# A change to a kernel

A Trainium2 kernel in raw Bass. Each change is traced through the code before it is run; then its result is given, and at the end why.

## The inputs

From the reference program:

~~~python
D_MODEL = 1024
BATCH = 1
SEQ = 512
DEPTH = 1
PLE_DIM = 256
D_MIX = D_MODEL
CONV_WIDTH = D_MIX // 2
CONV_HEADS = 8
POOL_WIDTH = D_MIX - CONV_WIDTH
POOL_WINDOWS = (2, 4, 8, 16)
POOL_GROUP = POOL_WIDTH // len(POOL_WINDOWS)
IN_PROJ_WIDTH = 3 * CONV_WIDTH + POOL_WIDTH
CONV_K = 3
PEER_HEADS = 8
PEER_QDIM = 256
PEER_HALF = PEER_QDIM // 2
N_KEYS = 128
N_EXPERTS = N_KEYS * N_KEYS
PEER_TOPK = 16
TOKEN_BLOCK = 128
EPS = 1e-6
DEPTH_2 = 2
CTX_LEN = 256
GRID_W = 64
N_MIXERS = 3
ROPE_BASE = 10000.0
BLOCK = 128
A_HEADS = 16
A_KV_HEADS = 4
A_GROUP = A_HEADS // A_KV_HEADS
A_HEAD_DIM = D_MODEL // A_HEADS
A_WIDTH = A_HEADS * A_HEAD_DIM
A_KV_WIDTH = A_KV_HEADS * A_HEAD_DIM
A_IN = 2 * A_WIDTH + 2 * A_KV_WIDTH
WINDOW = 128
B_HEADS = 16
B_NOPE = 64
B_ROPE = 32
B_V = 64
B_Q_LORA = D_MODEL // 2
B_KV_LORA = D_MODEL // 4
B_WIDTH = B_HEADS * B_V
B_IN = B_Q_LORA + B_KV_LORA + B_ROPE + B_WIDTH
C_INNER = 2 * D_MODEL
C_HEAD_DIM = 64
C_HEADS = C_INNER // C_HEAD_DIM
def setup_inputs(seed=0):
    out = dict(first_inputs(seed))
    for name, value in second_inputs(seed + 1).items():
        if name != "x":
            out[name + "_2"] = value
    return out
def setup_inputs(seed=0):
    import zlib
    import numpy as np
    out = dict(_drawn_inputs(seed))
    spreads = {}
    factors = {'g_ple': 7.696,
     'ctx_2': 3.675,
     'ada_b_2': 7.697,
     'norm_g_2': 8.0,
     'a_sink_2': 8.0,
     'b_q_norm_2': 8.0,
     'b_w_uq_2': 3.58,
     'b_kv_norm_2': 8.0}
    for name, (base, spread) in spreads.items():
        noise = np.random.default_rng([zlib.crc32(name.encode()), seed]).standard_normal(out[name].shape)
        drawn = base * np.exp(spread * noise) if base else spread * noise
        out[name] = __import__('jax').numpy.asarray(drawn.astype(out[name].dtype))
    for name, factor in factors.items():
        out[name] = (out[name] * factor).astype(out[name].dtype)
    return out
~~~

## The kernel

This version passes the check below. Parts that the changes do not touch are left out, as marked.

~~~python
import math
from collections import Counter
import numpy as np
import concourse.bass as bass
from concourse import mybir
from concourse.alu_op_type import AluOpType as ALU
# ... lines 7 to 12 stand in the diff
T = 512
NT = T // P
C = 256
TC = T + C
D = 1024
KC = D // P
EPS = 1e-6
POOL_WINDOWS = (2, 4, 8, 16)
PAD = max(POOL_WINDOWS) // 2
HEADS, TOPK, KEYS = 8, 16, 128
# ... lines 23 to 36 stand in the diff
BLOCK = 8
QUAD = 4
QUADS = N // QUAD
A_SCALE = 64 ** -0.5
B_SCALE = 96 ** -0.5
WINDOW = 128
MASKED = -1e30
SBUF_AT = 16512
# ... lines 45 to 48 left out
CONSTANTS = dict(ident=P, rot_a=P, rot_b=P, iota=P, mask=3 * P, cos_a=T, sin_a=T, cos_b=T, sin_b=T)
def columns(parts):
    at, out = 0, {}
# ... lines 52 to 75 left out
class Signals:
    def __init__(self, nc, known):
        self.nc, self.known = nc, known
        self.sems, self.count, self.value = {}, Counter(), {}
# ... lines 80 to 83 left out
    def tick(self, name, key, by=1):
        assert (name, key) not in self.value, (name, key)
        self.count[name] += by
        self.value[name, key] = self.count[name]
        return self.sem(name), by
    def at(self, name, key):
        value = self.known[name, key] if self.known else 1
        return self.sem(name), value
def write(nc, d, known):
    s = Signals(nc, known)
    tick, at = s.tick, s.at
    nc.alloc_sbuf_tensor("fence", [P, 92 * T], F32)
    arena = nc.alloc_sbuf_tensor_at("arena", [P, 92 * T], F32, offset=SBUF_AT)
    def area(first, *shape):
        flat = arena[:, first * T:first * T + math.prod(shape)]
        if len(shape) == 2:
            return flat.rearrange("p (a b) -> p a b", b=shape[1])
        if len(shape) == 3:
            return flat.rearrange("p (a b c) -> p a b c", b=shape[1], c=shape[2])
        return flat
    def columns_at(first, n):
        return arena[:, first:first + n]
    def rounded(name, first, *shape):
        return nc.alloc_sbuf_tensor_at(name, [P, *shape], F32R, offset=SBUF_AT + first * T * 4)[
            tuple(slice(None) for _ in range(len(shape) + 1))]
# ... lines 109 to 114 left out
    hh, hl = rounded("hidden_high", 38, DOWN_RING, N), rounded("hidden_low", 41, DOWN_RING, N)
    wh = [rounded(f"weights{i}_high", 64 + 4 * i, KC, P) for i in range(2)]
    wl = [rounded(f"weights{i}_low", 66 + 4 * i, KC, P) for i in range(2)]
    vec = nc.alloc_sbuf_tensor("vec", [P, N_VEC], F32)
    con = nc.alloc_sbuf_tensor("con", [P, N_CON], F32)
    ones = nc.alloc_sbuf_tensor("ones", [P, P], F32)
    eps = nc.alloc_sbuf_tensor("eps", [P, 2], F32)
    ada = nc.alloc_sbuf_tensor("ada", [P, 2, 3, KC, 2], F32)
    rstd = nc.alloc_sbuf_tensor("rstd", [P, T], F32)
    squares = [nc.alloc_sbuf_tensor(f"square{i}", [P, T], F32) for i in range(SQUARE_RING)]
    gathered = nc.alloc_sbuf_tensor("gathered", [P, T], F32)[:, :]
    fin_gain = nc.alloc_sbuf_tensor("fin_gain", [P, KC], F32)
    small = nc.alloc_sbuf_tensor("small", [P, 16, 8], F32)
    far_sink = nc.alloc_sbuf_tensor("far_sink", [P, 16], F32)
    psum = nc.alloc_psum_tensor("psum", [P, 8 * T], F32)
    bank = [psum[:, b * T:(b + 1) * T] for b in range(8)]
# ... lines 131 to 133 left out
    def K(name, rows=slice(0, P)):
# ... lines 135 to 137 left out
    win = [columns_at(first * T, T + 2 * PAD) for first in (41, 43)]
    pool_w, sub_keys, inv_count = area(80, 4, P), area(85, 16, KEYS), area(76, 4, T)
    pooled = area(72, 4, T)
    mix = area(24, KC, T)
    q = area(32, 16, T)
    idx = [area(82, NT, ENTRIES), area(83, NT, ENTRIES)]
    gate = area(84, NT, ENTRIES)
# ... lines 145 to 162 stand in the diff
    stage = [area(24, KEYS, STAGE), area(32, KEYS, STAGE)]
    iota = K("iota")
    hidden = area(10, HID_RING, N)
    weight = area(24, 2 * STAGES, BLOCK * STAGE)
    ada_w = [area(8 + 2 * j, D) for j in range(ADA_RING)]
    cond = area(12, 2, D)
# ... lines 169 to 171 left out
    choice_f, chosen, row_act, row_w = (columns_at(91 * T + i * P, P) for i in range(4))
# ... lines 173 to 180 left out
    v_rows = [area(36, TC), columns_at(36 * T + TC, TC)]
    a_go = area(76, KC, TC)
    tmp = area(90, T)
    qr = [columns_at(8 * T + c * TC, TC) for c in range(5)] + [columns_at(72 * T + c * TC, TC) for c in range(2)] + [
        columns_at(88 * T, TC)]
    prob = [columns_at(first * T, 641) for first in (36, 38, 46, 90)]
# ... lines 187 to 199 left out
    wq_at = (slice(0, 96), slice(96, 224))
    wq_v = [w[:, 0:896].rearrange("p (k n) -> p k n", n=224) for w in pair_w]
    wk_v = [w[:, 896:1152].rearrange("p (k n) -> p k n", n=128) for w in pair_w]
    b_prob = [columns_at(44 * T, TC), columns_at(44 * T + TC, TC), columns_at(60 * T, TC)]
    b_probt = [[area(first + 3 * half, TC // P, 2 * P) for half in range(2)] for first in (64, 10)]
    rope_rows = (slice(64, 96), slice(32, 64))
    head_rows = (slice(0, 96), slice(0, P))
# ... lines 207 to 222 left out
    def gain_of(name, c):
        of = {"mix": "g_mix", "ffn": "g_ffn", "ple": "g_ple", "final": "g_final", "out": "final_g", "b_cq": "q_norm",
              "b_ckv_x": "kv_norm", "b_ckv_ctx": "kv_norm"}
        if name in of:
            return V(of[name], c)
        if name == "a_x":
            return fin_gain[:, c:c + 1]
        layer, j = "ab".index(name[0]), int(name.endswith("ctx"))
# ... lines 231 to 240 left out
    def a_job(j):
        i, rest = divmod(j, 2 * (TC // P))
        return i, rest % 2, rest // 2
    def b_job(j):
        pair, rest = divmod(j, 2 * NT)
# ... lines 246 to 261 left out
    ROWS = []
    for n in range(ENTRIES + ROW_LAG):
        ROWS += [("u", n)] * (n < ENTRIES) + [("v", n - ROW_LAG)] * (n >= ROW_LAG)
    ROW_STEPS = [("job", j) for j in range(JOBS)] + [("up", n) for n in range(1, KEYS - UNDER_ROUTER)] + [
        ("down", e) for e in range(KEYS)]
    ROWS_AT = {step: [] for step in ROW_STEPS}
    LAST_ROWS = KEYS - 4
    used = rest = 0
    for step in ROW_STEPS:
# ... lines 271 to 275 left out
        else:
            rest = rest or len(ROWS) - used
            more = (n + 1) * rest // LAST_ROWS - n * rest // LAST_ROWS if n < LAST_ROWS else 0
        ROWS_AT[step] = list(range(used, used + more))
# ... lines 280 to 286 left out
    for at_step, step in enumerate(ROW_STEPS):
# ... lines 288 to 295 left out
    def tensor(PE):
# ... lines 297 to 400 left out
        def up_unit(i):
            if i >= 4:
                PE.wait_ge(*at("gelued", i - 4))
# ... lines 404 to 408 left out
        def keys_of(job):
            t, heads = job // 2, range(job % 2 * 4, job % 2 * 4 + 4)
            for i in range(2):
# ... lines 412 to 416 left out
                for n, head in enumerate(heads):
                    last = PE.matmul(bank[job % 2 * 2 + i][:, n * KEYS:(n + 1) * KEYS],
                                     q[:, head * 2 + i, t * P:(t + 1) * P], sub_keys[:, head * 2 + i, :], start=True, stop=True)
                last.then_inc(*tick("keyed", (job, i)))
        for n in range(UNDER_ROUTER):
# ... lines 422 to 424 left out
            if n - 2 in JOB_UNIT[:JOBS - 1]:
                keys_of(JOB_UNIT.index(n - 2) + 1)
        def scatter(i):
# ... lines 428 to 432 left out
            elif i == 0:
                PE.wait_ge(*at("entered", 2))
            for j in range(QUAD):
                last = PE.matmul(bank[b][:, j * KEYS:(j + 1) * KEYS], hot1[:, b * QUAD + j, :],
                                 hot0[:, b * QUAD + j, :], start=True, stop=True)
            last.then_inc(*tick("scattered", i))
        up_unit(UNDER_ROUTER)
        PE.wait_ge(*at("gated", JOBS - 1))
        for a, src in enumerate((idx[0], idx[1], gate)):
            for t in range(PICKED // P, NT):
                last = PE.transpose(bank[a][:, t * P:(t + 1) * P], src[:, t, :], K("ident"))
            last.then_inc(*tick("turned", a))
        for n in range(1, KEYS - UNDER_ROUTER):
            up_unit(UNDER_ROUTER + n)
            for i in range(quads_before(n - 1), quads_before(n)):
                scatter(i)
        for e in range(KEYS):
            u = unit("down", e)
            w, r = u % 2, e % DOWN_RING
            PE.wait_ge(*at("weights", u))
            PE.wait_ge(*at("hidden_low", e))
            for n in range(KC):
                if e == 0 and n < 4:
                    PE.wait_ge(*at("staged", QUADS - 4 + n))
                elif e == 0:
                    PE.wait_ge(*at("gelued", KEYS - 8 + n))
# ... lines 459 to 488 left out
        def rope(key, dst, b, rows, rot):
            PE.matmul(bank[b][0:rows, 0:T], rot, dst[0:rows, 0:T], start=True, stop=True).then_inc(
                *tick("rotated", key))
# ... lines 492 to 593 left out
        def turn(key, j, probs, n):
            PE.wait_ge(*at("normed", (key, j)))
            if j:
                PE.wait_ge(*at("prob_t", (key, j - 1)))
            for b in range(n):
                last = PE.transpose(PT[:, b * P:(b + 1) * P], probs[j % PROBS][:, b * P:(b + 1) * P], K("ident"))
            last.then_inc(*tick("prob_turned", (key, j)))
        def a_weigh(i, piece):
# ... lines 602 to 608 left out
            for half in range(2):
# ... lines 610 to 619 left out
                else:
                    j = piece - 2
                    t0, t1 = max(0, j - 1), min(NT, j + 2)
                    cols = local[:, j * 3 * P + (t0 - j + 1) * P:j * 3 * P + (t1 - j + 1) * P]
# ... lines 624 to 743 left out
        def b_weigh(pair, two, piece):
# ... lines 745 to 748 left out
            for half in range(2):
                head = 2 * pair + half
# ... lines 751 to 755 left out
        for step in range(6):
# ... lines 757 to 782 left out
    def scalar(ACT):
        ACT.wait_ge(*at("filled", "eps"))
        def high_weights(u):
# ... lines 786 to 790 left out
            ACT.activation(wh[u % 2], slots[u % RING], AF.Copy).then_inc(*tick("weights_high", u))
# ... lines 792 to 798 left out
        def root(name):
            chunks, width, b = NORMS[name]
            ACT.wait_ge(*at("norm_sum", (name, chunks - 1)))
            bias = eps[:, 1:2] if name == "a_x" else eps[:, 0:1]
            scale = 1.0 / (EPS * chunks * P) if name == "final" else 1.0 / (chunks * P)
            ACT.activation(inverse[name][:, 0:width], bank[b][:, 0:width], AF.Sqrt, bias=bias, scale=scale).then_inc(
                *tick("rooted", name))
        def highs(name):
            for c in range(NORMS[name][0]):
                high = norm_parts(name)[0][:, c, :]
                ACT.wait_ge(*at("normed", (name, c)))
                if shift_of(name, c) is None:
                    ACT.activation(high, normed_at(name, c), AF.Copy).then_inc(*tick("high", (name, c)))
                else:
                    ACT.activation(high, normed_at(name, c), AF.Identity, bias=shift_of(name, c)).then_inc(
# ... lines 814 to 816 left out
        def high_part(name, k, src, high):
            ACT.activation(high, src, AF.Copy).then_inc(*tick("high", (name, k)))
# ... lines 819 to 827 left out
        for n in range(16):
# ... lines 829 to 834 left out
            if n % 2 == 0 and n < 12:
                ACT.wait_ge(*at("unit", u))
                ACT.activation(up[:, n, PAD:PAD + T] if n < 4 else z[:, (n - 4) // 2, :], bank[n % 4], AF.Copy).then_inc(
                    *tick(*taken(n)))
            if n % 2 == 0 and 6 <= n <= 12:
                c = (n - 6) // 2
                ACT.wait_ge(*at("z", c))
                ACT.activation(mix[:, c, :], z[:, c, :], AF.Copy, scale=V("conv_w", 4 + c)).then_inc(*tick("conv0", c))
        for g in range(4):
            ACT.wait_ge(*at("pool_sum", g))
            ACT.activation(mix[:, 4 + g, :], bank[4 + g], AF.Copy, scale=V("pool_scale", g)).then_inc(
# ... lines 846 to 862 left out
        for n in range(16):
# ... lines 864 to 866 left out
            if n % 2 == 0:
                ACT.wait_ge(*at("unit", u))
                ACT.activation(q[:, n, :], bank[n % 4], AF.Copy).then_inc(*tick("q_a", n))
        def one_hots(i):
# ... lines 871 to 874 left out
            for j in range(QUAD):
                t = PICKED + i * QUAD + j
                last = ACT.activation(hot1[:, b * QUAD + j, :], iota, AF.Square, bias=entry[1][:, t:t + 1], scale=-1.0)
            last.then_inc(*tick("distance", i))
            ACT.wait_ge(*at("distance", i))
            ACT.activation(group, group, AF.Relu, bias=ones[:, 0:1], scale=-1.0).then_inc(*tick("hot1_odd", i))
        def up_unit(i):
            u = unit("up", i)
            high_weights(u + 1)
            if i > UNDER_ROUTER:
# ... lines 885 to 894 stand in the diff
        for half in range(2):
# ... lines 896 to 904 stand in the diff
                ACT.wait_ge(*at("row_used", ROWS.index(("u", (g + 1) * GROUP - 1))))
                ACT.activation(part, part, AF.Gelu_apprx_tanh).then_inc(*tick("row_act", g))
# ... lines 907 to 913 stand in the diff
        def stage_gates(i):
            half, where = i // (STAGE // QUAD), i % (STAGE // QUAD)
            if where == 0 and half >= 2:
                ACT.wait_ge(*at(f"g_out{half % 2}", half - 2))
            ACT.wait_ge(*at("scattered", i))
            ACT.activation(stage[half % 2][:, :, where * QUAD:(where + 1) * QUAD],
                           bank[i % 4].rearrange("p (j k) -> p k j", j=QUAD), AF.Copy).then_inc(*tick("staged", i))
        def load_gates(block):
            if block >= 2:
                ACT.wait_ge(*at("weighted", (block - 1) * BLOCK - 1))
# ... lines 924 to 930 stand in the diff
            ACT.activation(entry[a][:, PICKED:T], bank[a][:, PICKED:T], AF.Copy).then_inc(*tick("entered", a))
        ACT.wait_ge(*at("entered", 1))
        for n in range(1, KEYS - UNDER_ROUTER):
            up_unit(UNDER_ROUTER + n)
            for i in range(quads_before(n - 1), quads_before(n)):
# ... lines 936 to 941 left out
        def hidden_high(e):
            if e >= DOWN_RING:
                ACT.wait_ge(*at("unit", unit("down", e - DOWN_RING)))
            ACT.wait_ge(*at("weighted", e))
            ACT.activation(hh[:, e % DOWN_RING, :], hidden[:, e % HID_RING, :], AF.Copy).then_inc(
# ... lines 947 to 993 left out
        for p in range(2):
# ... lines 995 to 998 left out
            ACT.activation(kt[:, p, 0:T], bank[(1, 5)[p]], AF.Copy).then_inc(*tick("kt", p))
        for p in range(2):
# ... lines 1001 to 1003 left out
            ACT.activation(v_rows[p][:, 0:T], bank[(2, 0)[p]], AF.Copy).then_inc(*tick("v_rows", p))
        def v_evict(p):
            ACT.wait_ge(*at("v_turned", p))
            ACT.activation(vt[:, :, p * P:(p + 1) * P], PT[:, 0:TC].rearrange("p (t v) -> p t v", v=P), AF.Copy).then_inc(
# ... lines 1008 to 1022 left out
        for i in range(8):
# ... lines 1024 to 1028 left out
            ACT.activation(qr[i][:, 0:T], bank[2 * (i % 4)], AF.Copy).then_inc(*tick("qr", i))
        ACT.activation(mask_r[:, 3 * P:4 * P], K("ident"), AF.Copy)
        ACT.activation(mask_r[:, 0:3 * P], K("mask"), AF.Copy).then_inc(*tick("mask_r", 0))
        def exponents(key, j, probs, lo, hi, scale, turned):
            sm = small[:, j % 16, :]
            ACT.wait_ge(*at("maxed", (key, j)))
            if turned >= 0:
                ACT.wait_ge(*at("prob_turned", (key, turned)))
            ACT.activation(probs[j % len(probs)][:, 0:hi - lo], SC[j % 2][:, lo:hi], AF.Exp, bias=sm[:, 1:2], scale=scale,
                           accum_out=sm[:, 2:3]).then_inc(*tick("exped", (key, j)))
# ... lines 1039 to 1097 left out
        for n in range(2):
# ... lines 1099 to 1102 left out
            ACT.activation(ckv[:, n, 0:T], bank[(0, 4)[n]], AF.Copy).then_inc(*tick("ckv", n))
# ... lines 1104 to 1109 left out
        for i in range(2):
            ACT.activation(kh[0][0:96, i, 0:T], bank[2][0:96, 0:T], AF.Copy).then_inc(*tick("kr_x", i))
        for n in range(4):
# ... lines 1113 to 1115 left out
            ACT.activation(cq[:, n, :], bank[B_BANKS[n]], AF.Copy).then_inc(*tick("cq", n))
# ... lines 1117 to 1139 left out
        for n in range(2 * (TC // P)):
            t, half = divmod(n, 2)
            ACT.wait_ge(*at("v_up", n))
            ACT.activation(vp[:, t, half * T:(half + 1) * T], bank[B_BANKS[n % 8]], AF.Copy).then_inc(*tick("vp", n))
        def project(pair, step):
            k, q = kh[pair % 2], qh[pair % 2]
            if step < 2:
                cols, n = (slice(0, T), T) if step == 0 else (slice(T, TC), C)
# ... lines 1148 to 1151 left out
                ACT.activation(k[64:P, 1, cols], bank[7][64:P, 0:n], AF.Copy).then_inc(*tick("k_head", (pair, step)))
            elif step % 2 == 0:
                i = step // 2 - 1
                ACT.wait_ge(*at("q_up", (pair, i)))
                ACT.activation(q[head_rows[i], i, :], bank[7][head_rows[i], :], AF.Copy).then_inc(*tick("qh", (pair, i)))
        def b_exponents(j):
            exponents("b", j, b_prob, 0, TC, B_SCALE, j - PROBS)
        def b_turn(j):
# ... lines 1160 to 1163 left out
            ACT.activation(b_probt[t // 2][half][:, :, t % 2 * P:(t % 2 + 1) * P],
                           PT[:, 0:TC].rearrange("p (n c) -> p n c", c=P), AF.Copy).then_inc(*tick("prob_t", ("b", j)))
        for step in range(6):
# ... lines 1167 to 1189 left out
    def vector(DVE):
        DVE.wait_ge(*at("vec_loaded", 0))
        def low_weights(u):
# ... lines 1193 to 1195 left out
            DVE.tensor_tensor(wl[u % 2], slots[u % RING], wh[u % 2].bitcast(F32), ALU.subtract).then_inc(
                *tick("weights", u))
        def invert(name):
            one = inverse[name][:, 0:NORMS[name][1]]
            DVE.wait_ge(*at("rooted", name))
            DVE.reciprocal(one, one).then_inc(*tick("rstd", name))
            DVE.wait_ge(*at("rstd", name))
        def normalise_chunk(name, c):
            DVE.scalar_tensor_tensor(normed_at(name, c), norm_src[name][:, c, :], gain_of(name, c),
                                     inverse[name][:, 0:NORMS[name][1]], ALU.mult, ALU.mult).then_inc(
                                         *tick("normed", (name, c)))
        def norm(name):
            def low_part(c):
# ... lines 1209 to 1211 left out
                DVE.scalar_tensor_tensor(low, normed_at(name, c), 0.0 if shift is None else shift, high.bitcast(F32),
                                         ALU.add, ALU.subtract).then_inc(*tick("low", (name, c)))
# ... lines 1214 to 1221 left out
        def low_part(name, k, src, high, low):
            DVE.wait_ge(*at("high", (name, k)))
            DVE.tensor_tensor(low, src, high.bitcast(F32), ALU.subtract).then_inc(*tick("low", (name, k)))
        def step(key, inst):
            inst.then_inc(*tick("step", key))
            DVE.wait_ge(*at("step", key))
        def modulate(u):
            for j in ADA_AT[u]:
                DVE.wait_ge(*at(f"ada{j % ADA_RING}_in", j))
                for i in range(2):
                    if j and i == 0:
                        DVE.wait_ge(*at("ada_used", (j - 1, 0)))
                    DVE.scalar_tensor_tensor(ada_w[j % ADA_RING] if i else spent, ada_w[j % ADA_RING], 1.0,
                                             cond[:, i, :], ALU.mult, ALU.mult,
                                             accum_out=ada_v[:, 2 * j + i:2 * j + i + 1]).then_inc(
# ... lines 1237 to 1241 left out
        for n in range(16):
# ... lines 1243 to 1249 left out
            elif n % 2 and n < 12:
# ... lines 1251 to 1253 left out
                DVE.tensor_tensor(z[:, c, :], bank[n % 4], z[:, c, :], ALU.mult).then_inc(*tick(*taken(n)))
            elif n >= 8 and n % 2 == 0:
# ... lines 1256 to 1258 left out
                step(("conv1", c), DVE.scalar_tensor_tensor(y[:, 1:T], z[:, c, 0:T - 1], V("conv_w", c), y[:, 1:T],
                                                            ALU.mult, ALU.add))
                DVE.scalar_tensor_tensor(y[:, 0:T - 1], z[:, c, 1:T], V("conv_w", 8 + c), y[:, 0:T - 1],
                                         ALU.mult, ALU.add).then_inc(*tick("conv2", c))
            if n >= 12:
# ... lines 1264 to 1266 left out
                DVE.tensor_tensor(mix[:, c, :], bank[n % 4], mix[:, c, :], ALU.mult).then_inc(*tick(*taken(n)))
# ... lines 1268 to 1271 left out
        for n in range(8):
# ... lines 1273 to 1276 left out
            DVE.tensor_tensor(h[:, n, :], bank[n % 4], h[:, n, :], ALU.add).then_inc(*tick("mixed_in", n))
# ... lines 1278 to 1280 left out
        norm("ffn")
        for n in range(16):
            u = unit("w_q", n)
            if n:
                low_weights(u + 1)
            modulate(u)
# ... lines 1287 to 1371 stand in the diff
            DVE.wait_ge(*at(f"row{j % ROW_RING}_in", j))
            if table == "u":
                if entry == 0:
                    DVE.wait_ge(*at("x_rows", 1))
                DVE.scalar_tensor_tensor(one, one, 1.0, x_rows, ALU.mult, ALU.mult,
                                         accum_out=row_act[:, entry:entry + 1]).then_inc(*tick("row_used", j))
                return
            group = slice(entry, entry + GROUP)
            if entry % GROUP == 0:
                if entry == 0:
                    DVE.wait_ge(*at("gated", 1))
                DVE.wait_ge(*at("row_act", entry // GROUP))
                DVE.tensor_tensor(row_w[:, group], row_act[:, group], gate[:, 0, group], ALU.mult).then_inc(
                    *tick("row_w", entry // GROUP))
                DVE.wait_ge(*at("row_w", entry // GROUP))
            weight_of = row_w[:, entry:entry + 1]
            if entry == 0:
                DVE.tensor_scalar(row_acc, one, weight_of, None, ALU.mult).then_inc(*tick("row_used", j))
            else:
# ... lines 1391 to 1403 stand in the diff
            first = PICKED + i * QUAD
            if i >= 4:
                DVE.wait_ge(*at("scattered", i - 4))
            if i % 2 == 0:
                wide = entry[1][:, first:first + QUAD].rearrange("p (j o) -> p j o", o=1).to_broadcast([P, QUAD, KEYS])
                DVE.tensor_tensor(hot1[:, b * QUAD:(b + 1) * QUAD, :], keys, wide, ALU.is_equal).then_inc(
                    *tick("hot1_even", i))
            for j in range(QUAD):
                t = first + j
                last = DVE.tensor_scalar(hot0[:, b * QUAD + j, :], iota, entry[0][:, t:t + 1], entry[2][:, t:t + 1],
                                         ALU.is_equal, ALU.mult)
            last.then_inc(*tick("hot0", i))
        DVE.wait_ge(*at("entered", 2))
        for n in range(1, KEYS - UNDER_ROUTER):
# ... lines 1418 to 1420 left out
            for j in ROWS_AT["up", n]:
                use_row(j)
        def hidden_low(e):
            DVE.wait_ge(*at("weighted", e))
            DVE.wait_ge(*at("hidden_high", e))
            DVE.tensor_tensor(hl[:, e % DOWN_RING, :], hidden[:, e % HID_RING, :],
                              hh[:, e % DOWN_RING, :].bitcast(F32), ALU.subtract).then_inc(*tick("hidden_low", e))
        hidden_low(0)
        for e in range(KEYS):
# ... lines 1430 to 1432 left out
            for j in ROWS_AT["down", e]:
                use_row(j)
        for n in range(KC):
            DVE.wait_ge(*at("summed_down", n))
            DVE.tensor_tensor(h[:, n, :], bank[n], h[:, n, :], ALU.add).then_inc(*tick("peer_added", n))
        DVE.wait_ge(*at("ada_used", (47, 1)))
        biased = ada_v.rearrange("p (a j) -> p a j", j=2)
        step("biased", DVE.tensor_tensor(biased, biased, ada_b.rearrange("p (a o) -> p a o", o=1).to_broadcast([P, 48, 2]),
                                         ALU.add))
        ng = vec[:, VEC["norm_g"][0]:VEC["norm_g"][0] + 16].rearrange("p (l c) -> p l c", c=KC)
        for j in range(2):
            for layer in range(2):
                gain = ada[:, layer, 1, :, j]
                DVE.scalar_tensor_tensor(gain, gain, 1.0, ng[:, layer, :], ALU.add, ALU.mult).then_inc(
# ... lines 1447 to 1449 left out
        step("fin_gain", DVE.tensor_tensor(fin_gain[:, :], ada[:, 0, 1, :, 0], vec[:, first:first + KC], ALU.mult))
        sinks = vec[:, VEC["sink"][0]:VEC["sink"][0] + 16]
        step("far_sink", DVE.tensor_scalar(far_sink[:, :], sinks, 1.0 / A_SCALE, None, ALU.mult))
# ... lines 1453 to 1455 left out
        for n in range(KC):
# ... lines 1457 to 1460 left out
            DVE.tensor_tensor(sig[n % 2], sig[n % 2], bank[4 + n % 4], ALU.mult).then_inc(*tick("ple_gated", n))
            DVE.wait_ge(*at("ple_gated", n))
            DVE.tensor_tensor(h[:, n, :], h[:, n, :], sig[n % 2], ALU.add).then_inc(*tick("ple_added", n))
# ... lines 1464 to 1468 left out
        def rope(key, dst, b, rows, cos, sin, rotated=None):
            DVE.wait_ge(*at("rotated", rotated or key))
            DVE.tensor_tensor(tmp[rows, 0:T], bank[b][rows, 0:T], sin, ALU.mult).then_inc(*tick("rope_sin", key))
            step(("rope_cos", key), DVE.tensor_tensor(dst[rows, 0:T], dst[rows, 0:T], cos, ALU.mult))
            DVE.tensor_tensor(dst[rows, 0:T], dst[rows, 0:T], tmp[rows, 0:T], ALU.add).then_inc(*tick("roped", key))
            DVE.wait_ge(*at("roped", key))
# ... lines 1475 to 1502 left out
        def maxima(key, j, lo, hi, scale, sink=None, scored=None):
            sc, sm = SC[j % 2], small[:, j % 16, :]
            DVE.wait_ge(*at("scored", (key, j if scored is None else scored)))
# ... lines 1506 to 1508 left out
            DVE.tensor_scalar(sm[:, 1:2], sm[:, 0:1], -scale, None, ALU.mult).then_inc(*tick("maxed", (key, j)))
        def normalise(key, j, probs, n):
            pr, sm = probs[j % len(probs)], small[:, j % 16, :]
            DVE.wait_ge(*at("exped", (key, j)))
            step(("inverse", key, j), DVE.reciprocal(sm[:, 3:4], sm[:, 2:3]))
            DVE.tensor_scalar(pr[:, 0:n], pr[:, 0:n], sm[:, 3:4], None, ALU.mult).then_inc(*tick("normed", (key, j)))
# ... lines 1515 to 1520 left out
        def a_gates(i, part):
# ... lines 1522 to 1525 left out
            DVE.tensor_tensor(go, bank[6][:, 0:n], go, ALU.mult).then_inc(*tick("a_gated", (i, part)))
# ... lines 1527 to 1547 left out
        def context_out(n, b):
# ... lines 1549 to 1552 left out
            DVE.scalar_tensor_tensor(ctx[:, n, :], bank[b][:, C:2 * C], gain, ctx[:, n, :],
                                     ALU.mult, ALU.add).then_inc(*tick("a_ctx_out", n))
        def x_out(n, b):
            DVE.wait_ge(*at("unit", unit("a_out", n)))
            DVE.scalar_tensor_tensor(h[:, n, :], bank[b], ada[:, 0, 2, n, 0:1], h[:, n, :], ALU.mult, ALU.add).then_inc(
# ... lines 1558 to 1578 left out
        for i in range(2):
            context_sum(u, 3, kh[0][0:96, i, T:TC], slice(0, 96)).then_inc(*tick("kr_ctx", i))
# ... lines 1581 to 1603 left out
        def b_gates(pair):
            gx = b_go[:, pair, 0:T]
            DVE.wait_ge(*at("weighed", ("b", pair, 1)))
            DVE.tensor_tensor(gx, bank[6], gx, ALU.mult).then_inc(*tick("b_gated", pair))
# ... lines 1608 to 1627 left out
        for n in range(KC):
# ... lines 1629 to 1631 left out
            DVE.scalar_tensor_tensor(h[:, n, :], bank[b], ada[:, 1, 2, n, 0:1], h[:, n, :], ALU.mult, ALU.add).then_inc(
# ... lines 1633 to 1635 left out
    def gpsimd(POOL):
# ... lines 1637 to 1639 left out
        def gather(name, c):
# ... lines 1641 to 1648 left out
            POOL.tensor_tensor(total, square(name, 0) if c == 1 else total, square(name, c), ALU.add).then_inc(
# ... lines 1650 to 1654 left out
        for g, w in enumerate(POOL_WINDOWS):
            POOL.wait_ge(*at(*taken(g)))
            src, span, have = up[:, g, :], 1, T + 2 * PAD
            while span < w:
                dst = win[int(math.log2(span)) % 2]
                have -= span
                POOL.tensor_tensor(dst[:, 0:have], src[:, 0:have], src[:, span:span + have], ALU.add).then_inc(
# ... lines 1662 to 1665 left out
            POOL.tensor_tensor(pooled[:, g, :], src[:, lo:lo + T], inv_count[:, g, :], ALU.mult).then_inc(
                *tick("window", (g, "mean")))
            POOL.wait_ge(*at("window", (g, "mean")))
            POOL.tensor_tensor(pooled[:, g, :], pooled[:, g, :], up[:, g, PAD:PAD + T], ALU.subtract).then_inc(
# ... lines 1670 to 1672 left out
        def fetch_row(j):
            if j >= len(ROWS):
                return
            if j >= ROW_RING:
                POOL.wait_ge(*at("row_used", j - ROW_RING))
            table, entry = ROWS[j]
            POOL.indirect_dma_start(rows[j % ROW_RING], None, d[f"{table}_rows"], bass.IndirectOffsetOnAxis(
                ap=chosen[:, entry:entry + 1].bitcast(U32), axis=0)).then_inc(*tick(f"row{j % ROW_RING}_in", j, 16))
        for i in range(UNDER_ROUTER + 1):
            u = unit("up", i) + 1
# ... lines 1683 to 1692 stand in the diff
            one = hidden[:, e % HID_RING, :].rearrange("p (s t) -> p s t", t=STAGE)
            block = weight[:, e // BLOCK % 2 * STAGES:(e // BLOCK % 2 + 1) * STAGES, :]
            gates = block.rearrange("p s (e t) -> p s e t", t=STAGE)[:, :, e % BLOCK, :]
            POOL.wait_ge(*at(f"hidden{e % HID_RING}_in", e))
            POOL.wait_ge(*at(f"g{e // BLOCK % 2}_in", e // BLOCK))
            POOL.tensor_tensor(one, one, gates, ALU.mult).then_inc(*tick("weighted", e))
        for kind, n in ROW_STEPS[JOBS:]:
# ... lines 1700 to 1704 left out
            for j in ROWS_AT[kind, n]:
                fetch_row(j + ROW_RING)
# ... lines 1707 to 1716 left out
    def sync(SP):
        def load_unit(u):
            if RING <= u < N_UNITS:
                SP.wait_ge(*low_done(u - RING))
            if unit("down") <= u < unit("ple"):
                e = u - unit("down")
                SP.dma_start(slots[u % RING].rearrange("p k n -> p (k n)"), d["v_rows"][e * P:(e + 1) * P, :]).then_inc(
                    *tick(f"slot{u % RING}_loaded", u, 16))
            elif u < N_UNITS:
                at_u = u if u < unit("down") else u - KEYS
                SP.dma_start(slots[u % RING], d["stream"][at_u, :, :, :]).then_inc(
                    *tick(f"slot{u % RING}_loaded", u, 16))
        def load(name, key, dst, src):
            SP.dma_start(dst, src).then_inc(*tick(name, key, 16))
        for c in range(4):
            load(f"x{c}_loaded", 0, h[:, 2 * c:2 * c + 2, :], d["x"][:, 2 * c:2 * c + 2, :])
        load_unit(0)
        load("vec_loaded", 0, vec[:, :], d["vectors"])
        load_unit(1)
        load("cond_loaded", 0, cond, d["cond"])
        def load_ada(j):
            if j >= ADA_RING:
                SP.wait_ge(*at("ada_used", (j - ADA_RING, 1)))
            load(f"ada{j % ADA_RING}_in", j, ada_w[j % ADA_RING], d["ada_w"][j, :, :])
        for j in range(ADA_RING):
# ... lines 1742 to 1744 left out
        load("inv_count_loaded", 0, inv_count, d["inv_count"])
        load("pool_w_loaded", 0, pool_w, d["pool_w"])
        load("con_loaded", 0, con[:, :], d["constants"])
        load("sub_keys_loaded", 0, sub_keys, d["sub_keys"])
        for u in range(unit("up")):
            load_unit(u + RING)
            for j in ADA_AT[u]:
                if j + ADA_RING < 48:
                    load_ada(j + ADA_RING)
        load_unit(unit("up") + RING)
# ... lines 1755 to 1766 stand in the diff
            store_hidden(UNDER_ROUTER + n)
            for part in range(STAGES):
                last = (part + 1) * (STAGE // QUAD) - 1
                if quads_before(n - 1) <= last < quads_before(n):
                    SP.wait_ge(*at("staged", last))
                    load(f"g_out{part % 2}", part, d["G"][part, :, :, :], stage[part % 2])
            if n == KEYS - UNDER_ROUTER - LAST_UPS + 2:
                for part in (0, 1):
                    SP.wait_ge(*at(f"g_out{part}", STAGES - 2 + part))
                for e in range(HID_RING):
                    load_hidden(e)
        load("ple_loaded", 0, ple_w, d["ple_w"])
        load("emb_loaded", 0, emb, d["p"])
        for e in range(KEYS):
            load_unit(unit("down", e) + RING + 1)
            if e + HID_RING < KEYS:
                load_hidden(e + HID_RING)
        SP.wait_ge(*at("weighted", KEYS - 1))
        load("ctx_loaded", 0, ctx, d["ctx"])
        for u in range(unit("ple") + RING + 1, unit("a_k") + RING + 1):
            load_unit(u)
        for u in range(unit("a_k") + RING + 1, unit("b_gate", 7) + RING + 1):
            load_unit(u)
            if u == unit("b_gate") + RING:
                SP.wait_ge(*at("normed", ("b_ckv_ctx", 1)))
                load("wv_loaded", 0, wv, d["wv"])
        for pair in range(8):
            if pair >= 2:
                SP.wait_ge(*at("q_up", (pair - 2, 1)))
            load(f"pair{pair % 2}_loaded", pair, pair_w[pair % 2], d["pair_w"][pair, :, :])
        for u in range(unit("b_gate", 7) + RING + 1, N_UNITS):
            load_unit(u)
        for i in range(4):
            SP.wait_ge(*at("normed", ("out", 2 * i + 1)))
            load(f"out{i}_written", 0, d["out"][:, 2 * i:2 * i + 2, :], xn[:, 2 * i:2 * i + 2, :])
        for i in range(4):
            SP.wait_ge(*at(f"out{i}_written", 0))
# ... lines 1804 to 1831 left out
        at = CON[name][0]
# ... lines 1833 to 1838 left out
    put("iota", np.tile(np.arange(P, dtype=np.float32), (P, 1)))
# ... lines 1840 to 1851 left out
def kernel(**inputs):
# ... lines 1853 to 1904 left out
    def build(known):
# ... lines 1906 to 1908 left out
        d["hidden"] = nc.dram_tensor("hidden", (KEYS, P, N), F32, kind="Internal").ap()
# ... lines 1910 to 1916 left out
~~~

## The check

Each version is built for the chip and then run in the instruction-level simulator with its race detector on. The run must end, and the outputs must be finite and agree with the reference within bounds. A version can fail by a data race, a semaphore race, a deadlock, NaN or inf, wrong values, a read of memory that it has not written, or a refusal by the build. The simulator fills memory that was never written with NaN and refuses most reads of bytes that still belong to an earlier tile. The race detector takes semaphore waits and drains, with what follows from them, as order. Queue order serves between TensorE's matmuls and transposes, except in the row-tile case below; on another engine it does not order a compute instruction's write after an earlier compute instruction's read, whatever the distance. It also counts as data races, when nothing orders them, two engines on one PSUM bank and 32-partition quadrant, reads included; two matmuls from different row tiles of one tiling mode into one bank and quadrant; and two Pool instructions in which different Q7 cores both read or both write the same 16 partitions, the cores being counted from each operand's start partition. A wait on an engine's compute instruction covers its earlier compute instructions. Most reads of SBUF or PSUM bytes last written under another tensor's name are refused, padding included.

## Change 1, to the kernel above

~~~diff
--- before.py
+++ after.py
@@ -7,6 +7,7 @@
 F32 = mybir.dt.float32
 F32R = mybir.dt.float32r
 U32 = mybir.dt.uint32
+BF16 = mybir.dt.bfloat16
 AF = mybir.ActivationFunctionType
 AX = mybir.AxisListType
 P = 128
@@ -23,14 +24,15 @@
 ENTRIES = HEADS * TOPK
 RING = 4
 JOBS = 2 * NT
-JOB_UNIT = [0, 8, 17, 29, 41, 53, 65, 77, 88]
+JOB_UNIT = [0, 8, 17, 26, 38, 51, 63, 76, 88]
 UNDER_ROUTER = JOB_UNIT[-1]
 LAST_UPS = 8
-HID_RING, DOWN_RING, ROW_RING, ADA_RING = 4, 3, 4, 2
+HID_RING, DOWN_RING, ROW_RING, ADA_RING, OUT_RING = 4, 3, 4, 2, 3
 PICKED = P
 N = T - PICKED
 GROUP = 8
-JOB_ROWS = [0, 0, 6, 10, 10, 10, 10, 10]
+JOB_ROWS = [0, 0, 0, 13, 13, 13, 13, 14]
+PLACES = 14
 ROW_LAG = sum(JOB_ROWS) + 6
 STAGE = 32
 STAGES = N // STAGE
@@ -145,18 +147,20 @@
     scr = area(26, 2, NT, KEYS)
     cand = area(28, NT, TOPK * TOPK)
     scr2 = area(30, NT, TOPK * TOPK)
-    eq = area(76, NT * TOPK, TOPK)
+    eq = nc.alloc_sbuf_tensor_at("eq", [P, NT, TOPK, TOPK], BF16, offset=SBUF_AT + 76 * T * 4)[:, :, :, :]
+    iota16 = nc.alloc_sbuf_tensor("iota16", [P, TOPK], BF16)[:, :]
     misc = arena[:, 78 * T:80 * T]
     val = misc[:, 0:128].rearrange("p (s t k) -> p s t k", s=2, t=NT)
-    ind = misc[:, 128:256].rearrange("p (s t k) -> p s t k", s=2, t=NT)
-    indf = misc[:, 256:384].rearrange("p (s t k) -> p s t k", s=2, t=NT)
+    ind = [misc[:, a:a + 128].rearrange("p (s t k) -> p s t k", s=2, t=NT) for a in (128, 256)]
+    indf = nc.alloc_sbuf_tensor_at("indf", [P, 2, NT, TOPK], BF16, offset=SBUF_AT + (78 * T + 704) * 4)[:, :, :, :]
     top = misc[:, 384:448].rearrange("p (t k) -> p t k", t=NT)
     pos = misc[:, 448:512].rearrange("p (t k) -> p t k", t=NT)
     ab = misc[:, 512:640].rearrange("p (s t k) -> p s t k", s=2, t=NT)
-    abf = misc[:, 640:768].rearrange("p (s t k) -> p s t k", s=2, t=NT)
+    abf = nc.alloc_sbuf_tensor_at("abf", [P, 2, NT, TOPK], BF16, offset=SBUF_AT + (78 * T + 640) * 4)[:, :, :, :]
     ex = [misc[:, 768 + 64 * i:832 + 64 * i].rearrange("p (t k) -> p t k", t=NT) for i in range(2)]
-    tot = misc[:, 896:900]
-    gelued = [area(8 + i, N) for i in range(2)]
+    tot = [misc[:, 896 + 4 * i:900 + 4 * i] for i in range(2)]
+    less = misc[:, 904:908]
+    gelued = [columns_at(8 * T, N), columns_at(8 * T + N, N), columns_at(13 * T, N)]
     entry = [area(40, T), area(41, T), area(42, T)]
     hot1 = area(43, 16, KEYS)
     hot0 = area(76, 16, KEYS)
@@ -885,10 +889,10 @@
                 for g in range(quads_before(i - UNDER_ROUTER - 1), quads_before(i - UNDER_ROUTER)):
                     if g % 2:
                         one_hots(g)
-            if i >= 2:
-                ACT.wait_ge(*at(f"hidden_out{i % 2}", i - 2))
+            if i >= OUT_RING:
+                ACT.wait_ge(*at(f"hidden_out{i % OUT_RING}", i - OUT_RING))
             ACT.wait_ge(*at("unit", u))
-            ACT.activation(gelued[i % 2], bank[4 + i % 4][:, 0:N], AF.Gelu_apprx_tanh).then_inc(*tick("gelued", i))
+            ACT.activation(gelued[i % OUT_RING], bank[4 + i % 4][:, 0:N], AF.Gelu_apprx_tanh).then_inc(*tick("gelued", i))
         ACT.wait_ge(*at("q_v", 15))
         ACT.wait_ge(*at("q_a", 14))
         ACT.wait_ge(*at("ada_used", (47, 1)))
@@ -896,9 +900,14 @@
             ACT.wait_ge(*at("x_turned", half))
             ACT.activation(x_rows[0:PICKED, half * T:(half + 1) * T], bank[6 + half][0:PICKED, :], AF.Copy).then_inc(
                 *tick("x_rows", half))
-        def exponents_of(job):
-            ACT.wait_ge(*at("lowered", job))
-            ACT.activation(ex[job % 2], ex[job % 2], AF.Exp).then_inc(*tick("ex", job))
+        def finish_job(job):
+            ACT.wait_ge(*at("ab", job))
+            for t in range(NT):
+                last = ACT.activation(ex[job % 2][:, t, :], top[:, t, :], AF.Exp, bias=less[:, t:t + 1],
+                                      accum_out=tot[job % 2][:, t:t + 1])
+            last.then_inc(*tick("ex", job))
+            ACT.activation(indf, ind[job % 2].bitcast(U32), AF.Copy)
+            ACT.activation(abf, ab.bitcast(U32), AF.Copy).then_inc(*tick("floats", job))
         def gelu_rows(step):
             for g in GELU_AT.get(step, []):
                 part = row_act[:, g * GROUP:(g + 1) * GROUP]
@@ -907,7 +916,7 @@
         for n in range(UNDER_ROUTER):
             if n in JOB_UNIT[1:]:
                 job = JOB_UNIT.index(n)
-                exponents_of(job - 1)
+                finish_job(job - 1)
             up_unit(n)
             if n in JOB_UNIT[1:]:
                 gelu_rows(("job", job))
@@ -924,7 +933,7 @@
             ACT.dma_start(weight[:, block % 2 * STAGES:(block % 2 + 1) * STAGES, :],
                           d["G"][:, :, block * BLOCK:(block + 1) * BLOCK, :].rearrange("s p e t -> p s (e t)")).then_inc(
                               *tick(f"g{block % 2}_in", block, 16))
-        exponents_of(JOBS - 1)
+        finish_job(JOBS - 1)
         up_unit(UNDER_ROUTER)
         for a in range(3):
             ACT.wait_ge(*at("turned", a))
@@ -1287,85 +1296,94 @@
             if n % 2:
                 DVE.wait_ge(*at("unit", u))
                 DVE.tensor_copy(q[:, n, :], bank[n % 4]).then_inc(*tick("q_v", n))
-        def finish_gates(job):
-            t, cols = job // 2, slice(job % 2 * 64, job % 2 * 64 + 64)
-            e = ex[job % 2]
-            DVE.wait_ge(*at("ex", job))
-            step(("tot", job), DVE.tensor_reduce(tot, e, AX.X, ALU.add))
-            step(("rtot", job), DVE.reciprocal(tot, tot))
-            DVE.tensor_tensor(gate[:, t, cols].rearrange("p (n k) -> p n k", k=TOPK), e,
-                              tot.rearrange("p (t o) -> p t o", o=1).to_broadcast([P, NT, TOPK]), ALU.mult).then_inc(
-                                  *tick("gated", job))
-            DVE.wait_ge(*at("gated", job))
         def route(job):
             tile, cols = job // 2, slice(job % 2 * 64, job % 2 * 64 + 64)
             score = [bank[job % 2 * 2 + i].rearrange("p (t k) -> p t k", t=NT) for i in range(2)]
-            rows_left = list(ROWS_AT["job", job])
-            def rest(key, inst, at_least=0):
-                inst.then_inc(*tick("step", key))
-                if len(rows_left) > at_least:
-                    use_row(rows_left.pop(0))
-                DVE.wait_ge(*at("step", key))
+            number = ind[job % 2]
             for i in range(2):
                 DVE.wait_ge(*at("keyed", (job, i)))
                 for t in range(NT):
                     last = DVE.max(val[:, i, t, 0:8], score[i][:, t, :])
-            rest(("val", job), last, 11)
+            rest(("val", job), last)
             for i in range(2):
                 for t in range(NT):
                     last = DVE.match_replace(scr[:, i, t, :], val[:, i, t, 0:8], score[i][:, t, :], -3e38)
-            rest(("scr", job), last, 10)
+            rest(("scr", job), last)
             for i in range(2):
                 for t in range(NT):
                     DVE.max(val[:, i, t, 8:16], scr[:, i, t, :])
-                    last = DVE.max_index(ind[:, i, t, 0:8].bitcast(U32), val[:, i, t, 0:8], score[i][:, t, :])
+                    last = DVE.max_index(number[:, i, t, 0:8].bitcast(U32), val[:, i, t, 0:8], score[i][:, t, :])
                 last.then_inc(*tick("found", (job, i)))
-            if len(rows_left) > 9:
-                use_row(rows_left.pop(0))
+            use_rows_due(job)
             DVE.wait_ge(*at("found", (job, 1)))
             if job:
-                finish_gates(job - 1)
+                pick(job - 1)
             for i in range(2):
                 for t in range(NT):
-                    DVE.max_index(ind[:, i, t, 8:16].bitcast(U32), val[:, i, t, 8:16], scr[:, i, t, :])
+                    DVE.max_index(number[:, i, t, 8:16].bitcast(U32), val[:, i, t, 8:16], scr[:, i, t, :])
             for t in range(NT):
                 last = DVE.tensor_tensor(
                     cand[:, t, :].rearrange("p (a b) -> p a b", a=TOPK),
                     val[:, 0, t, :].rearrange("p (a o) -> p a o", o=1).to_broadcast([P, TOPK, TOPK]),
                     val[:, 1, t, :].rearrange("p (o b) -> p o b", o=1).to_broadcast([P, TOPK, TOPK]), ALU.add)
-            rest(("cand", job), last, 8)
-            DVE.tensor_copy(indf, ind.bitcast(U32))
+            rest(("cand", job), last)
             for t in range(NT):
                 last = DVE.max(top[:, t, 0:8], cand[:, t, :])
-            rest(("top", job), last, 7)
+            rest(("top", job), last)
             for t in range(NT):
                 last = DVE.match_replace(scr2[:, t, :], top[:, t, 0:8], cand[:, t, :], -3e38)
-            rest(("scr2", job), last, 6)
+            rest(("scr2", job), last)
             for t in range(NT):
                 DVE.max(top[:, t, 8:16], scr2[:, t, :])
                 last = DVE.max_index(pos[:, t, 0:8].bitcast(U32), top[:, t, 0:8], cand[:, t, :])
-            rest(("top2", job), last, 5)
+            rest(("top2", job), last)
             for t in range(NT):
                 last = DVE.max_index(pos[:, t, 8:16].bitcast(U32), top[:, t, 8:16], scr2[:, t, :])
-            rest(("pos", job), last, 4)
-            DVE.tensor_tensor(ex[job % 2], top, top[:, :, 0:1].to_broadcast([P, NT, TOPK]), ALU.subtract).then_inc(
-                *tick("lowered", job))
+            rest(("pos", job), last)
+            DVE.tensor_scalar(less.rearrange("p (t o) -> p t o", o=1), top[:, :, 0:1], -1.0, None, ALU.mult)
             DVE.tensor_scalar(ab[:, 0, :, :].bitcast(U32), pos.bitcast(U32), 4, None, ALU.logical_shift_right)
-            rest(("ab", job), DVE.tensor_scalar(ab[:, 1, :, :].bitcast(U32), pos.bitcast(U32), 15, None,
-                                                ALU.bitwise_and), 3)
-            rest(("abf", job), DVE.tensor_copy(abf, ab.bitcast(U32)), 2)
-            iota16 = iota[:, 0:TOPK].rearrange("p (o a) -> p o a", o=1).to_broadcast([P, NT * TOPK, TOPK])
+            DVE.tensor_scalar(ab[:, 1, :, :].bitcast(U32), pos.bitcast(U32), 15, None, ALU.bitwise_and).then_inc(
+                *tick("ab", job))
+            use_rows_due(job)
+        def pick(job):
+            tile, cols = job // 2, slice(job % 2 * 64, job % 2 * 64 + 64)
+            DVE.wait_ge(*at("ex", job))
+            DVE.reciprocal(tot[job % 2], tot[job % 2]).then_inc(*tick("step", ("rtot", job)))
+            use_rows_due(job + 1)
+            DVE.wait_ge(*at("step", ("rtot", job)))
+            for t in range(NT):
+                head = job % 2 * 4 + t
+                last = DVE.tensor_scalar(gate[:, tile, head * TOPK:(head + 1) * TOPK], ex[job % 2][:, t, :],
+                                         tot[job % 2][:, t:t + 1], None, ALU.mult)
+            last.then_inc(*tick("gated", job))
+            DVE.wait_ge(*at("floats", job))
             for i in range(2):
-                place = abf[:, i, :, :].rearrange("p t (k o) -> p (t k) o", o=1).to_broadcast([P, NT * TOPK, TOPK])
-                step(("eq", job, i), DVE.tensor_tensor(eq, iota16, place, ALU.is_equal))
-                for t in range(NT):
-                    e = eq[:, t * TOPK:(t + 1) * TOPK, :]
-                    last = DVE.tensor_tensor(
-                        e, e, indf[:, i, t, :].rearrange("p (o a) -> p o a", o=1).to_broadcast([P, TOPK, TOPK]), ALU.mult)
-                rest(("picked", job, i), last, 1 - i)
+                place = abf[:, i, :, :].rearrange("p t (k o) -> p t k o", o=1).to_broadcast([P, NT, TOPK, TOPK])
+                number = indf[:, i, :, :].rearrange("p t (o a) -> p t o a", o=1).to_broadcast([P, NT, TOPK, TOPK])
+                nth = iota16.rearrange("p (o u a) -> p o u a", o=1, u=1).to_broadcast([P, NT, TOPK, TOPK])
+                DVE.tensor_tensor(eq, nth, place, ALU.is_equal).then_inc(*tick("step", ("eq", job, i)))
+                use_rows_due(job + 1)
+                DVE.wait_ge(*at("step", ("eq", job, i)))
+                DVE.tensor_tensor(eq, eq, number, ALU.mult).then_inc(*tick("step", ("picked", job, i)))
+                use_rows_due(job + 1)
+                DVE.wait_ge(*at("step", ("picked", job, i)))
                 step(("idx", job, i), DVE.tensor_reduce(
-                    idx[i][:, tile, cols].rearrange("p (n k) -> p n k", k=TOPK),
-                    eq.rearrange("p (t k) a -> p t k a", t=NT), AX.X, ALU.add))
+                    idx[i][:, tile, cols].rearrange("p (n k) -> p n k", k=TOPK), eq, AX.X, ALU.add))
+            if job == 1:
+                step("choice", DVE.scalar_tensor_tensor(choice_f, idx[0][:, 0, :], float(KEYS), idx[1][:, 0, :],
+                                                        ALU.mult, ALU.add))
+                DVE.tensor_copy(chosen.bitcast(U32), choice_f).then_inc(*tick("chosen", 0))
+        places = Counter()
+        def use_rows_due(job):
+            if job < JOBS:
+                n, of = places[job], len(ROWS_AT["job", job])
+                for k in range(n * of // PLACES, (n + 1) * of // PLACES):
+                    use_row(ROWS_AT["job", job][k])
+                places[job] += 1
+        def rest(key, inst):
+            inst.then_inc(*tick("step", key))
+            use_rows_due(key[1])
+            DVE.wait_ge(*at("step", key))
         def use_row(j):
             table, entry = ROWS[j]
             one = rows[j % ROW_RING]
@@ -1391,13 +1409,10 @@
                 DVE.wait_ge(*at("row_used", ROWS.index(("v", entry - 1))))
                 DVE.scalar_tensor_tensor(row_acc, one, weight_of, row_acc, ALU.mult, ALU.add).then_inc(
                     *tick("row_used", j))
+        step("iota16", DVE.tensor_copy(iota16, iota[:, 0:TOPK]))
         for job in range(JOBS):
             route(job)
-            if job == 1:
-                step("choice", DVE.scalar_tensor_tensor(choice_f, idx[0][:, 0, :], float(KEYS), idx[1][:, 0, :],
-                                                        ALU.mult, ALU.add))
-                DVE.tensor_copy(chosen.bitcast(U32), choice_f).then_inc(*tick("chosen", 0))
-        finish_gates(JOBS - 1)
+        pick(JOBS - 1)
         keys = iota.rearrange("p (o k) -> p o k", o=1).to_broadcast([P, QUAD, KEYS])
         def one_hots(i):
             b = i % 4
@@ -1683,10 +1698,10 @@
             POOL.wait_ge(*at("weights_high", u))
             POOL.tensor_tensor(wl[u % 2], slots[u % RING], wh[u % 2].bitcast(F32), ALU.subtract).then_inc(
                 *tick("weights_pool", u))
-            if i == JOB_UNIT[2] + 1:
+            if i == JOB_UNIT[2] + 6:
                 POOL.wait_ge(*at("chosen", 0))
-            if JOB_UNIT[2] + 1 <= i < JOB_UNIT[2] + 1 + ROW_RING:
-                fetch_row(i - JOB_UNIT[2] - 1)
+            if JOB_UNIT[2] + 6 <= i < JOB_UNIT[2] + 6 + ROW_RING:
+                fetch_row(i - JOB_UNIT[2] - 6)
             for row in FETCH_AT.get(i, []):
                 fetch_row(row + ROW_RING)
         def weigh_hidden(e):
@@ -1755,12 +1770,12 @@
         def load_hidden(e):
             if e >= HID_RING:
                 SP.wait_ge(*at("hidden_low", e - HID_RING))
-            SP.wait_ge(*at(f"hidden_out{e % 2}", e))
+            SP.wait_ge(*at(f"hidden_out{e % OUT_RING}", e))
             load(f"hidden{e % HID_RING}_in", e, hidden[:, e % HID_RING, :], d["hidden"][e, :, :])
         def store_hidden(i):
             load_unit(unit("up", i) + RING + 1)
             SP.wait_ge(*at("gelued", i))
-            load(f"hidden_out{i % 2}", i, d["hidden"][i, :, :], gelued[i % 2])
+            load(f"hidden_out{i % OUT_RING}", i, d["hidden"][i, :, :], gelued[i % OUT_RING])
         for i in range(UNDER_ROUTER + 1):
             store_hidden(i)
         for n in range(1, KEYS - UNDER_ROUTER):
~~~

### Trace

1. The hunks, in order.
- BF16 is added as a dtype name.
- JOB_UNIT is re-spaced, OUT_RING=3 and PLACES=14 appear, and JOB_ROWS becomes 0,0,0,13,13,13,13,14.
- `eq`, `indf` and `abf` become named BF16 tensors over the arena, and `iota16` is a new tensor.
- `ind` and `tot` are doubled, `less` is added, and `gelued` becomes a ring of three.
- ACT: the wait before `gelued` uses OUT_RING; `exponents_of` becomes `finish_job`, which waits on "ab" and ticks "ex" and "floats".
- DVE: `finish_gates` goes. `route(job)` stops after "ab", and the new `pick(job)` does gates, one-hot selection and `idx`. "lowered" goes. "choice" and "chosen" move into `pick(1)`.
- DVE copies `iota16` before the jobs, and the tail call becomes `pick(JOBS - 1)`.
- Pool: the row fetch starts at JOB_UNIT[2]+6.
- SP: three `hidden_out` semaphores.

2. Do the new places overlap? `eq` holds 4*16*16 = 1024 bf16, 2048 bytes, so it spans 76T to 77T, short of `misc` at 78T. Inside `misc`, `ind` takes 128..384, `top` 384..448, `pos` 448..512 and `ab` 512..640. `abf` is 256 bytes, 640..704, and `indf` 704..768. `ex` is 768..896, `tot` 896..904 and `less` 904..908. These are disjoint. `eq`, `indf` and `abf` are each written and read under their own names, and the later `hot0` over 76T..80T is written under the arena's name before the scatter matmuls read it.

3. Does `gelued[2]` at 13T..13T+384 hit anything live? `hidden` is 4*384 = 1536 columns from 10T, ending at 13T exactly. `cond` spans 12T..16T and is read by `modulate` until ada_used (47,1). ACT runs `ACT.wait_ge(*at("ada_used", (47, 1)))` before its first up unit, which closes that overlap. The places of `rows`, `x_rows` and `row_acc` are in left-out lines.

4. The ring of three: unit 3 writes `gelued[0]` after waiting `hidden_out0` for store 0, and unit 4 uses slot 1 after store 1. `load_hidden(e)` waits `hidden_out{e % OUT_RING}` for e. The store, its wait and the load agree for e = 0, 3 and 127 (slots 0, 0, 1).

5. Buffers between DVE and ACT. `finish_job(job)` waits "ab", the last DVE instruction that fills `ab`; the wait covers the earlier ones, so `less`, `top` and `ind` are ready. May ACT overwrite `indf` while `pick(job-1)` reads it? `pick(job-1)` runs inside `route(job)` ahead of "ab", so the "ab" wait orders it. May DVE overwrite `top` or `less` early? `route(job)` writes them after `pick(job-1)`, which waits "ex" of job-1. `ab` is covered by `DVE.wait_ge(*at("floats", job))`. `ind` is written before the pick, but it alternates between two buffers; job-2's buffer was released by floats (job-2), awaited in `route(job-1)`.

6. Precision and operand shapes. Indices reach 127 and places 15, both exact in bf16, and the reduce adds one nonzero to zeros into fp32 `idx`. The `eq` operands have three free dimensions; the Trainium skill's page on DVE scalar operands names the two-tensor form as three 3-D patterns, so the count fits.

7. Row places. For job 3, `route` calls `use_rows_due` after val, scr and found (3), five times in `pick(2)` (rtot, eq, picked, eq, picked), then for cand, top, scr2, top2, pos and ab (6): 14 in all, equal to PLACES. Thus 13 or 14 rows are all consumed. Job 0 has 9 calls and no rows. Jobs 1 and 2 have none either, so no row precedes "chosen", which is ticked in `pick(1)` inside `route(2)`. The sum stays 66, keeping ROW_LAG at 72, so only "u" rows fall under the router.

8. Does Pool stall? At i = 17+6 = 23 it waits "chosen". That needs ex (1), issued by ACT at n = 17 before `up_unit(17)`, and keyed (2), issued by PE at n = 10. Neither needs Pool past unit 23, so no cycle appears in the printed lines.

9. `step("iota16", DVE.tensor_copy(iota16, iota[:, 0:TOPK]))` moves the first DVE read of `con` ahead of the "keyed" wait. Whether "con_loaded" is ordered before it depends on left-out lines in `tensor` and `vector`. This stays undecided.

10. Now the consumers of what `pick` produces. Previously job 7 finished both `idx` reductions in `route(7)`, and then `finish_gates(7)` ticked "gated" last. Now `pick(7)` runs, in order: wait "ex", reciprocal, four `tensor_scalar` into `gate` with `last.then_inc(*tick("gated", job))`, wait "floats", eq, multiply, reduce into `idx[0][:, 3, 64:128]`, and the same for `idx[1]`. So "gated" reaches 8 before either final `idx` write is issued.

11. Who relies on "gated" for `idx`? PE does: `PE.wait_ge(*at("gated", JOBS - 1))`, then `for a, src in enumerate((idx[0], idx[1], gate))`, with t running 1..3 in `PE.transpose(bank[a][...], src[:, t, :], K("ident"))`. At a=0, t=3 it reads all 128 columns of `idx[0][:, 3, :]`; columns 64..127 are written by the reduce behind "gated". The same holds for `idx[1]`.

12. Could something else order the pair? A wait covers earlier DVE instructions, not later ones. `up_unit(UNDER_ROUTER)` stands ahead of the PE wait; its low weights come from Pool, whose loop covers `range(UNDER_ROUTER + 1)`, and its "gelued" wait is on ACT. ACT's `finish_job(7)` precedes the `idx` reduces and does not follow them. The reduce increments "step", which only DVE awaits in the printed code. Between "gated" and the last `idx` write lie six DVE operations, four of them over 1024 elements, while PE needs only the semaphore. The read is unordered with the write. `idx` tiles 1 and 2 are safe, being finished in earlier picks; tile 3's second half is not.

13. Is any other "gated" user hurt? `use_row` for "v" entry 0 waits gated (1) and reads `gate`, which is written by then. "chosen" follows the choice step after both reduces of `pick(1)`.

14. Weighing: the unordered PE read of `idx` against the DVE reduces of `pick(7)` holds on every schedule, since no wait joins them. Stale or never-written index columns would follow from the same fault, so NaN or an unwritten read is the second possibility. The `iota16` read would also be a race if its order is missing. Layout, rings and row counts close. The forecast is a data race on `idx`.

Verdict before the run: it fails with a data race (chance of passing: 4 in 100).

### Result

The version produced NaN or inf.

~~~text
NonfiniteError: psum has 8192 nan elements, 16.666666666666664%
~~~

## Trying a fix

Steps 10 to 12 found it. 8192 NaN at 16.67% means 49152 elements read: `bank[a][:, PICKED:T]`, 128 by 384. The 8192 are partitions 64..127 by 128 tokens of tile 3, as transposed from the unwritten `idx[a][:, 3, 64:128]`. PE must await the last `idx` reduce.

~~~diff
--- before.py
+++ after.py
@@ -443,4 +443,5 @@
         up_unit(UNDER_ROUTER)
         PE.wait_ge(*at("gated", JOBS - 1))
+        PE.wait_ge(*at("step", ("idx", JOBS - 1, 1)))
         for a, src in enumerate((idx[0], idx[1], gate)):
             for t in range(PICKED // P, NT):
~~~

The added wait names the last reduce of `pick(7)`, which covers both `idx` tables and `gate`. DVE waits on that same tick before any later "step" increment, so the uncounted ones follow the counted ones. The reduce needs only ACT's "ex" and "floats", issued before `up_unit(UNDER_ROUTER)`, so no cycle appears. Two risks weigh against it: the early `iota16` read of `con`, whose order rests on left-out lines, and arena places that are not printed. Chance of passing: 82 in 100.

The patched version passed the check.

The pass confirms that PE lacked an order behind the `idx` reduces; the patched version was not run on a chip. It cures the fault and keeps the change. It gives up the overlap of the `idx[0]` transposes with the second selection, and the "gated" wait is now redundant. The forecast's "needs only ACT's "ex" and "floats"" is false: `route(7)` also waits "keyed" and its rows.

## Why change 1 failed

The deciding rule is in the check: a wait on an engine's compute instruction covers its earlier compute instructions, not its later ones. Before the change `finish_gates(JOBS - 1)` ran after `route(7)` had finished both `idx` reductions, so "gated" covered them. A chip could be harmed: the Trainium skill's architecture overview has engines ordered only through semaphores, so PE could read stale index bytes (not run).

The trace in hindsight. Steps 10 to 12 reached the cause; step 14 forecast the wrong kind of failure, a data race, and wrote: "NaN or an unwritten read is the second possibility". Printed code favoured NaN: no printed line before `pick(7)` writes `idx[0][:, 3, 64:128]`, PE transposes once "gated" arrives, and the first `idx` reduction still has the "floats" wait, a compare and a multiply ahead of it. ACT then copies that bank, so the NaN fill reaches a checked operand.

Step 7 is false in "The sum stays 66, keeping ROW_LAG at 72": the old JOB_ROWS add to 56, so ROW_LAG goes from 62 to 72. Its conclusion stands, since 66 rows are fewer than 72.

Step 12 miscounts in "lie six DVE operations, four of them over 1024 elements". Five operations lie between "gated" and the last `idx` reduction, six counting it, and all six run over 1024 elements per partition.

Step 9's open `iota16` read remains in the patched version, whose check raised nothing there.

To carry over. When a reordering moves work behind an existing semaphore increment, list every buffer that each waiter on it reads and confirm that the last write still precedes the increment or that another wait of the reader covers it. If the exposed bytes have no earlier write and the reader starts at once, weigh NaN or an unwritten read above a race report.
